# A change to a kernel

A Trainium2 kernel in raw Bass. Each change is traced through the code before it is run; then its result is given, and at the end why.

## The inputs

From the reference program:

~~~python
D_MODEL = 1024
BATCH = 1
SEQ = 512
DEPTH = 2
CTX_LEN = 256
GRID_W = 64
POOL_WINDOWS = (2, 4, 8, 16)
POOL_GROUPS = len(POOL_WINDOWS)
POOL_GROUP_DIM = D_MODEL // 8
POOL_DIM = POOL_GROUPS * POOL_GROUP_DIM
MLA_HEADS = 8
QK_NOPE = 64
QK_ROPE = 32
V_DIM = 64
Q_LORA = D_MODEL // 4
KV_LORA = D_MODEL // 8
QK_DIM = QK_NOPE + QK_ROPE
KV_OFF = POOL_DIM + Q_LORA
MIX_IN = POOL_DIM + Q_LORA + KV_LORA + QK_ROPE
MIX_OUT = POOL_DIM + MLA_HEADS * V_DIM
ROPE_THETA = 10000.0
Q_BLOCK = 128
CONV_WIDTH = 31
N_EXPERTS = 16
EXPERT_FF = D_MODEL
CAPACITY_FACTOR = 2
EPS = 1e-6
N_EVEN = (DEPTH + 1) // 2
N_ODD = DEPTH // 2
kernel_name = "hybrid_pool_mla_conformer_ecmoe_dit"
_drawn_inputs = setup_inputs
def setup_inputs(seed: int = 0) -> dict:
    key = jax.random.key(seed)
    ks = jax.random.split(key, 32)
    nrm = lambda k, shape, s: jax.random.normal(k, shape, jnp.float32) * s
    D, L = D_MODEL, DEPTH
    return {
        "x": nrm(ks[0], (BATCH, SEQ, D), 1.0),
        "c": nrm(ks[1], (BATCH, D), 1.0),
        "ctx": nrm(ks[2], (BATCH, CTX_LEN, D), 1.0),
        "c_ctx": nrm(ks[3], (D,), 1.0),
        "ada_w": nrm(ks[4], (L, D, 6 * D), 0.5 * D ** -0.5),
        "ada_b": nrm(ks[5], (L, 6 * D), 0.02),
        "norm1_g": 1.0 + nrm(ks[6], (L, D), 0.02),
        "norm2_g": 1.0 + nrm(ks[7], (L, D), 0.02),
        "mix_w_in": nrm(ks[8], (N_EVEN, D, MIX_IN), D ** -0.5),
        "pool_w": nrm(ks[9], (N_EVEN, POOL_GROUPS, POOL_GROUP_DIM, POOL_GROUP_DIM), POOL_GROUP_DIM ** -0.5),
        "pool_scale": 1.0 + nrm(ks[10], (N_EVEN, POOL_DIM), 0.1),
        "q_norm_g": 1.0 + nrm(ks[11], (N_EVEN, Q_LORA), 0.02),
        "kv_norm_g": 1.0 + nrm(ks[12], (N_EVEN, KV_LORA), 0.02),
        "w_uq": nrm(ks[13], (N_EVEN, Q_LORA, MLA_HEADS * QK_DIM), Q_LORA ** -0.5),
        "w_ukv": nrm(ks[14], (N_EVEN, KV_LORA, MLA_HEADS * (QK_NOPE + V_DIM)), KV_LORA ** -0.5),
        "mix_w_out": nrm(ks[15], (N_EVEN, MIX_OUT, D), MIX_OUT ** -0.5),
        "conv_w_pw1": nrm(ks[16], (N_ODD, D, 2 * D), D ** -0.5),
        "conv_b_pw1": nrm(ks[17], (N_ODD, 2 * D), 0.02),
        "conv_w_dw": nrm(ks[18], (N_ODD, CONV_WIDTH, D), CONV_WIDTH ** -0.5),
        "conv_b_dw": nrm(ks[19], (N_ODD, D), 0.02),
        "conv_ln_g": 1.0 + nrm(ks[20], (N_ODD, D), 0.02),
        "conv_ln_b": nrm(ks[21], (N_ODD, D), 0.02),
        "conv_w_pw2": nrm(ks[22], (N_ODD, D, D), D ** -0.5),
        "conv_b_pw2": nrm(ks[23], (N_ODD, D), 0.02),
        "router_w": nrm(ks[24], (L, D, N_EXPERTS), D ** -0.5),
        "exp_wg": nrm(ks[25], (L, N_EXPERTS, D, EXPERT_FF), D ** -0.5),
        "exp_wu": nrm(ks[26], (L, N_EXPERTS, D, EXPERT_FF), D ** -0.5),
        "exp_wd": nrm(ks[27], (L, N_EXPERTS, EXPERT_FF, D), EXPERT_FF ** -0.5),
        "final_g": 1.0 + nrm(ks[28], (D,), 0.02),
    }
def setup_inputs(seed=0):
    import zlib
    import numpy as np
    out = dict(_drawn_inputs(seed))
    spreads = {}
    factors = {'ctx': 6.266,
     'c_ctx': 2.984,
     'norm1_g': 8.0,
     'norm2_g': 6.322,
     'q_norm_g': 8.0,
     'kv_norm_g': 8.0,
     'conv_b_pw1': 28.027,
     'conv_b_dw': 26.583,
     'conv_ln_g': 37.239,
     'conv_ln_b': 53.746,
     'conv_b_pw2': 28.82,
     'final_g': 7.479}
    for name, (base, spread) in spreads.items():
        noise = np.random.default_rng([zlib.crc32(name.encode()), seed]).standard_normal(out[name].shape)
        drawn = base * np.exp(spread * noise) if base else spread * noise
        out[name] = __import__('jax').numpy.asarray(drawn.astype(out[name].dtype))
    for name, factor in factors.items():
        out[name] = (out[name] * factor).astype(out[name].dtype)
    return out
~~~

## The kernel

This version passes the check below. Parts that the changes do not touch are left out, as marked.

~~~python
import concourse.bass as bass
from concourse import mybir
from contextlib import ExitStack
D = 1024
N = 512
NCTX = 256
T = N // 128
CT = NCTX // 128
KT = T + CT
K8 = D // 128
HEADS = 8
NOPE = 64
# ... lines 13 to 21 left out
CONVW = 31
HALO = CONVW // 2
EXPERTS = 16
PAIRS = EXPERTS // 2
CAP = 2 * N // EXPERTS
SCALE = float(QK) ** -0.5
EPS = 1e-6
SLOTS = 6
# ... lines 30 to 38 stand in the diff
    o += [("cT", (k,), "VS"[k % 2]) for k in range(K8 // 2)]
    o += [("xT", (k,), "VS"[k % 2]) for k in range(K8)]
    o += [("zlat", (4,), "V"), ("zlat", (5,), "V"), ("zlat", (0,), "V"), ("latT", (4,), "S"),
          ("zpool", (0,), "S"), ("latT", (5,), "S"), ("zlat", (1,), "V"), ("latT", (0,), "S"),
          ("zpool", (1,), "S"), ("zlat", (2,), "V"), ("latT", (1,), "S"), ("zpool", (2,), "S"),
          ("zlat", (3,), "V"), ("latT", (2,), "S"), ("zpool", (3,), "S"), ("latT", (3,), "S")]
# ... lines 45 to 54 stand in the diff
        o += [(kind, (t, 0), "V")]
        if t:
            o += [("hT", (t - 1, 0), "V"), ("hT", (t - 1, 1), "S")]
# ... lines 58 to 88 stand in the diff
PLACES = {(n >= IN_L1, kind, args): n for n, (kind, args, _) in enumerate(ITEMS)}
def place(layer, kind, *args):
# ... lines 91 to 126 stand in the diff
    def __call__(self, ins):
        self.n += 1
        ins.then_inc(self.sem, 1)
        self.eng.wait_ge(self.sem, self.n)
def build(nc, x_in, c_in, ctx_in, cctx_in, ada_w, ada_b, norm1_g, norm2_g, mix_w_in, pool_w, pool_scale,
# ... lines 132 to 138 left out
    with stack:
        def sb(name, shape):
            return stack.enter_context(nc.sbuf_tensor(name, shape, fp32))
        def sem(name):
            return stack.enter_context(nc.semaphore(name))
# ... lines 144 to 146 left out
        hT = sb("hT", [128, K8, N])
        consts = sb("consts", [128, 128 + 64 + 2])
        ident, iota, pick = consts[:, 0:128], consts[:, 128:192], consts[:, 192:194]
        ones = sb("ones", [128, 128])
# ... lines 151 to 153 left out
        cond = sb("cond", [128, K8, 32])
# ... lines 155 to 159 left out
        g1_row = sb("g1_row", [128, D])
        g2_row = sb("g2_row", [128, D])
        dwT = sb("dwT", [128, K8, CONVW])
# ... lines 163 to 172 left out
        ARENA = 11450
        arena = sb("arena", [128, ARENA])
# ... lines 175 to 189 left out
        cut = carver(0)
# ... lines 191 to 208 left out
        exps = cut(2, KT * 128)
        exps_flat = exps.rearrange("p a b -> p (a b)")
# ... lines 211 to 217 stand in the diff
        pT = hT_flat[:, 4 * N:4 * N + 2 * KT * 128].rearrange("p (a b) -> p a b", a=2)
        diffT = hT_flat[:, 4 * N:6 * N].rearrange("p (a b) -> p a b", a=2)
# ... lines 220 to 222 left out
        cut = carver(0)
# ... lines 224 to 232 left out
        cut = carver(ROUTE)
        aff = cut(T, EXPERTS)
        shifted = cut(T, EXPERTS)
        slot_of = cut(T, EXPERTS)
        aff_cols = cut(3, T)
        top8 = cut(8)
        cut = carver(0)
# ... lines 240 to 246 stand in the diff
        tap_diag = cut(2, PE_TAPS, 128)
        sig = cut(2, N)
        ln_sq = cut(2, N)
        odd_taps = cut(2, N)
        shift = cut(N)
# ... lines 252 to 259 stand in the diff
        slot_in = [sem(f"slot_in{q}") for q in range(SLOTS)]
        moe_used = sem("moe_used")
        ones_set, cond_ready, filled, drained_v, drained_s = map(
            sem, ("ones_set", "cond_ready", "filled", "drained_v", "drained_s"))
        drained = {"V": drained_v, "S": drained_s}
        v_chain, s_chain, p_chain = sem("v_chain"), sem("s_chain"), sem("p_chain")
        ssq_ready, rstd_ready, xn_ready, x_updated = map(sem, ("ssq_ready", "rstd_ready", "xn_ready", "x_updated"))
        cols_ready, diag_ready = sem("cols_ready"), sem("diag_ready")
# ... lines 268 to 270 left out
        max_step, scores_ready, bias_ready, exp_done, pT_ready, pT_drained, o_ready, recip_done, o_done = map(
            sem, ("max_step", "scores_ready", "bias_ready", "exp_done", "pT_ready", "pT_drained", "o_ready", "recip_done",
                  "o_done"))
        aff_exp_done, aff_ready, slots_ready = map(
            sem, ("aff_exp_done", "aff_ready", "slots_ready"))
        onehot_built, xs_filled, xs_drained_v, xs_drained_s, gT_filled, gT_drained = map(
            sem, ("onehot_built", "xs_filled", "xs_drained_v", "xs_drained_s", "gT_filled", "gT_drained"))
# ... lines 278 to 284 stand in the diff
            sem, ("ln_root_done", "scaled", "swish_done", "bias_in", "bias_added"))
        final_in, out_ready, out_done = sem("final_in"), sem("out_ready"), sem("out_done")
        block = stack.enter_context(nc.Block())
        NORM = {("n1", 0): 0, "ctx": 4, ("n2", 0): 6, ("n1", 1): 10, ("n2", 1): 14, "final": 18}
        def column(v):
            return v.rearrange("(p k) -> p k", k=K8)
        def slot(g):
            return ring[:, g % SLOTS, :]
        @block.sync
        def _(sp):
            sp.dma_start(cond_raw[:, 0, :], column(c_in[0, :])).then_inc(cond_in, 16)
            sp.dma_start(cond_raw[:, 1, :], column(cctx_in)).then_inc(cond_in, 16)
            sp.dma_start(consts[:, :], small_tab).then_inc(consts_in, 16)
            sp.dma_start(x[:, :, :], x_in[0, :, :].rearrange("(t p) d -> p t d", p=128)).then_inc(x_arrived, 16)
# ... lines 299 to 309 stand in the diff
                assert len(parts) == 1 + (g in TWO_DMAS)
                if g >= SLOTS:
                    slot_free(g)
# ... lines 313 to 319 stand in the diff
            at = 0
            for v in (b_pw1[0, :], b_dw[0, :], ln_g[0, :], ln_b[0, :], pool_scale[0, :], q_norm_g[0, :], kv_norm_g[0, :]):
                n = v.shape[0] // 128
                sp.dma_start(vec_rows[at:at + n, :], v.rearrange("(c p) -> c p", p=128)).then_inc(params_in, 16)
# ... lines 324 to 338 left out
            sp.dma_start(rope_q, rope_tab[:, 0:N]).then_inc(attn_w_in, 16)
            sp.dma_start(rope_k.rearrange("p a t r -> p (a t r)"), rope_tab[:, N:N + 2 * T * ROPE])\
              .then_inc(attn_w_in, 16)
            sp.dma_start(uq, w_uq[0, :, :].rearrange("(k p) n -> p k n", p=128)).then_inc(attn_w_in, 16)
            sp.dma_start(ukv, w_ukv[0, :, :]).then_inc(attn_w_in, 16)
# ... lines 344 to 358 stand in the diff
                    w = (exp_wg, exp_wu, exp_wd)[q // 4]
                    src = w[l, :, :, :].rearrange("(g e) (p k) n -> g p e (k n)", e=2, k=K8)
# ... lines 361 to 363 left out
                    else:
                        sp.wait_ge(moe_used, j * 12 + (MOE_GRANULES * l + q - SLOTS + 1))
                    sp.dma_start(ring[:, s, :].rearrange("p (e n) -> p e n", e=2),
                                 src[j, :, :, 2 * D * (q % 4):2 * D * (q % 4 + 1)]).then_inc(slot_in[s], 16)
# ... lines 368 to 370 left out
            for q in range(4):
                g = G_PW1 + q
# ... lines 373 to 382 stand in the diff
            for t in range(T):
                sp.wait_ge(out_ready, t + 1)
                sp.dma_start(out[0, t * 128:(t + 1) * 128, :], xn[:, t, :]).then_inc(out_done, 16)
            sp.wait_ge(out_done, 16 * T)
        @block.tensor
        def _(pe):
# ... lines 389 to 392 left out
            def drained_through(n, engines="VS"):
                for e in engines:
                    if drains(e, n):
                        pe.wait_ge(drained[e], drains(e, n))
# ... lines 397 to 408 left out
            def moments(c):
                pe.wait_ge(centred, c + 1)
                nc.tensor.matmul(PS[:, 6, :], one_dth[:, :], conv[:, c, :], start=c == 0, stop=c == K8 - 1)
                pe.wait_ge(sq_ready, c + 1)
                last = nc.tensor.matmul(PS[:, 7, :], one_dth[:, :], ln_sq[:, c % 2, :], start=c == 0, stop=c == K8 - 1)
                if c < K8 - 1:
                    last.then_inc(moments_added, 1)
                return last
            def fill(n):
# ... lines 418 to 420 left out
                if n >= NB and n not in (len(L0), IN_L1):
                    e = ITEMS[n - NB][2]
                    pe.wait_ge(drained[e], drains(e, n - NB))
                B = PS[:, bank, :]
                if kind == "params":
                    pe.wait_ge(consts_in, 16)
                    pe.wait_ge(params_in, 16 * 8)
                    for c in range(K8):
# ... lines 429 to 447 stand in the diff
                        for t in range(T):
# ... lines 449 to 463 left out
                elif kind == "latT":
                    t = args[0]
                    pe.wait_ge(drained_v, drains("V", place(0, "zlat", t)))
                    row = lat[:, LAT_ORDER.index(t) % 2, :]
# ... lines 468 to 489 left out
                elif kind == "value":
                    kt = args[0]
                    drained_through(place(0, "latT", 3), "S")
                    pe.wait_ge(attn_w_in, 16 * 4)
                    w = ukv.rearrange("p (h e) -> p h e", h=HEADS)[:, :, NOPE:NOPE + VD]
                    last = nc.tensor.matmul(B, kvT[:, kt * 128:(kt + 1) * 128], w, start=True, stop=True)
# ... lines 496 to 502 stand in the diff
                    pe.wait_ge(o_done, UNITS)
                    for t in range(T):
                        last = transpose(B[:, t * 128:(t + 1) * 128], o_heads[:, t, args[0] * 128:(args[0] + 1) * 128])
                elif kind == "mix":
                    t, half = args
                    drained_through(place(0, "oT", 3))
                    wait_granule(G_MIXOUT)
# ... lines 510 to 513 left out
                elif kind in ("hT", "h1T"):
                    t, half = args
# ... lines 516 to 534 left out
                elif kind in ("pwg", "pwa"):
# ... lines 536 to 540 left out
                    for k in range(K8):
                        last = nc.tensor.matmul(B, w[:, k, int(kind == "pwg"), (c % 2) * 128:(c % 2) * 128 + 128],
                                                hT[:, k, :], start=k == 0, stop=k == K8 - 1)
                elif kind == "taps":
# ... lines 545 to 556 stand in the diff
                elif kind == "moments":
                    moments(K8 - 2)
                    last = moments(K8 - 1)
                elif kind == "pw2":
                    t, half = args
                    wait_granule(G_PW2)
# ... lines 563 to 572 left out
            S = [PS[:, 2 * b:2 * b + 2, :].rearrange("p a b -> p (a b)") for b in range(2)]
# ... lines 574 to 702 left out
        def _(act_e):
            sc = nc.scalar
            chain = Chain(act_e, s_chain)
            def square(m, source, junk):
                sc.activation(junk, source, ACT.Square, accum_out=ssq[:, m:m + 1]).then_inc(ssq_ready, 1)
            def drain(n):
# ... lines 709 to 726 left out
                    return
                if kind in ("mix", "pw2") and args[1] == 1:
                    t = args[0]
                    act_e.wait_ge(x_updated, 8 * l + 2 * t + 2)
                    m = NORM[("n2", l)] + t
                    square(m, x[:, t, :], xn[:, t, :])
                    return
                if kind == "logit":
                    t = args[0]
                    act_e.wait_ge(drained_v, drains("V", n))
# ... lines 737 to 744 stand in the diff
                    sc.activation(ln_sq[:, c % 2, :], conv[:, c, :], ACT.Square).then_inc(sq_ready, 1)
                if kind == "moments":
                    act_e.wait_ge(drained_v, drains("V", n))
                    sc.activation(ln_rstd, ln_rstd, ACT.Sqrt).then_inc(ln_root_done, 1)
                    for t in range(T):
                        act_e.wait_ge(scaled, t + 1)
# ... lines 751 to 786 left out
                elif kind == "row":
                    s, half = args
                    row = (g1_row if s == 2 else g2_row)[:, :].rearrange("p (n k) -> p k n", k=K8)
# ... lines 790 to 792 left out
                elif kind in ("hT", "h1T"):
# ... lines 794 to 800 stand in the diff
                                             ACT.Identity, bias=cols[:, l, 3 * norm, 0, k:k + 1],
                                             scale=amp[:, l, norm, 0, k:k + 1])
                elif kind == "affT":
                    last = sc.activation(affT[0:EXPERTS, :], B[0:EXPERTS, :], ACT.Copy)
                elif kind == "pwg":
                    c = args[0]
                    if c >= 2:
                        act_e.wait_ge(drained_v, drains("V", place(1, "pwa", c - 2)))
                    last = sc.activation(sig[:, c % 2, :], B, ACT.Sigmoid, bias=g_bias[:, c:c + 1])
                last.then_inc(drained_s, 1)
            act_e.wait_ge(cond_in, 32)
            for v in range(2):
                sc.activation(cond[:, :, 16 * v:16 * v + 16], cond_raw[:, v, :].unsqueeze(2).to_broadcast([128, K8, 16]),
                              ACT.Silu).then_inc(cond_ready, 1)
            act_e.wait_ge(x_arrived, 16)
            for t in range(T):
                square(t, x[:, t, :], xn[:, t, :])
            act_e.wait_ge(ctx_arrived, 16)
# ... lines 819 to 822 left out
            S = [PS[:, 2 * b:2 * b + 2, :].rearrange("p a b -> p (a b)") for b in range(2)]
# ... lines 824 to 872 left out
            def mixture(l):
# ... lines 874 to 876 left out
                pair(l, PAIRS - 1, False)
            mixture(0)
# ... lines 879 to 884 stand in the diff
            act_e.wait_ge(x_updated, 16)
            act_e.dma_start(g1_row[:, :], final_g.unsqueeze(0).to_broadcast([128, D])).then_inc(final_in, 16)
            mixture(1)
            for t in range(T):
                act_e.wait_ge(scat_added, 16 * PAIRS - 8 + 2 * t + 2)
                square(NORM["final"] + t, x[:, t, :], xn[:, t, :])
        @block.vector
# ... lines 892 to 898 stand in the diff
            def amplitude(l, norm, samples=1):
                for i in range(samples):
                    last = v.scalar_tensor_tensor(amp[:, l, norm, i, :], cols[:, l, 3 * norm + 1, i, :], 1.0,
                                                  ng[:, l, norm, :], ALU.add, ALU.mult)
                return last
            def section(l, s, bank_ap):
# ... lines 905 to 911 stand in the diff
                tmp = ada_rows[:, half, :]
                v.tensor_tensor(tmp, B, g1_row[:, half * N:(half + 1) * N], ALU.mult).then_inc(drained_v, 1)
                dve.wait_ge(drained_v, drains("V", place(l, "pw2" if l else "mix", t, half)))
                if l:
# ... lines 916 to 936 stand in the diff
                for r in range(CAP // 8):
                    chain(v.max(top8[0:EXPERTS, :], src))
# ... lines 939 to 946 left out
            def drain(n):
# ... lines 948 to 961 left out
                elif kind == "sel":
# ... lines 963 to 965 left out
                    if s in (1, 4):
                        chain(section(0, s, B[:, 0:16]))
                        amplitude(0, s // 3, 2).then_inc(drained_v, 1)
                    else:
                        section(0, s, B[:, 0:16]).then_inc(drained_v, 1)
                    dve.wait_ge(drained_v, drains("V", n))
# ... lines 972 to 979 stand in the diff
                        k = 2 * args[0] + j if i else args[0]
                        dst, src = (hcT[:, k, :], B[:, j * NCTX:(j + 1) * NCTX]) if i else (hT[:, k, :], B)
                        last = v.tensor_scalar(dst, src, amp[:, 0, 0, i, k:k + 1], cols[:, 0, 0, i, k:k + 1],
                                               ALU.mult, ALU.add)
                elif kind == "zlat":
                    t = args[0]
                    seq = LAT_ORDER.index(t)
                    row = lat[:, seq % 2, :]
# ... lines 988 to 1012 left out
                elif kind == "band":
                    if args[0] >= 2:
                        dve.wait_ge(filled, place(0, "poolw", args[0] - 2) + 1)
                    last = v.tensor_copy(diffT[:, args[0] % 2, :], B)
                elif kind == "value":
                    last = v.tensor_copy(values[:, args[0], :], B)
# ... lines 1019 to 1029 stand in the diff
                    t, half = args
# ... lines 1031 to 1038 stand in the diff
                    norm = int(kind == "hT")
                    for i in range(4):
# ... lines 1041 to 1044 left out
                elif kind == "logit":
                    t = args[0]
                    chain(v.reduce_max(aff_cols[:, 0, t:t + 1], B[:, 0:EXPERTS], AX.X))
                    v.tensor_scalar(shifted[:, t, :], B[:, 0:EXPERTS], aff_cols[:, 0, t:t + 1], None, ALU.subtract)\
                     .then_inc(drained_v, 1)
# ... lines 1050 to 1052 left out
                    chain(v.reciprocal(aff_cols[:, 2, t:t + 1], aff_cols[:, 1, t:t + 1]))
                    v.tensor_scalar(aff[:, t, :], shifted[:, t, :], aff_cols[:, 2, t:t + 1], None, ALU.mult)\
# ... lines 1055 to 1061 stand in the diff
                    if c == 0:
                        dve.wait_ge(halo_set, 4)
                    if c >= 2:
                        dve.wait_ge(filled, place(1, "taps", c - 2) + 1)
                    v.scalar_tensor_tensor(u_pad[:, c % 2, HALO:HALO + N], B, a_bias[:, c:c + 1], sig[:, c % 2, :],
                                           ALU.add, ALU.mult).then_inc(drained_v, 1)
# ... lines 1068 to 1074 stand in the diff
                        if j == 0:
                            ins = v.tensor_scalar(to, u, dwT[:, c, 0:1], dw_bias[:, c:c + 1], ALU.mult, ALU.add)
# ... lines 1077 to 1095 stand in the diff
                    chain(v.tensor_copy(ln_mean, PS[:, 6, :]))
                    chain(v.tensor_tensor(shift, ln_mean, ln_mean, ALU.mult))
                    v.scalar_tensor_tensor(ln_rstd, PS[:, 7, :], EPS, shift, ALU.add, ALU.subtract)\
                     .then_inc(drained_v, 1)
# ... lines 1100 to 1118 left out
            S = [PS[:, 2 * b:2 * b + 2, :].rearrange("p a b -> p (a b)") for b in range(2)]
# ... lines 1120 to 1194 left out
            def mixture(l):
# ... lines 1196 to 1198 left out
                with dve.Fori(0, PAIRS - 1, 1) as j:
                    pair(l, j, True)
# ... lines 1201 to 1210 stand in the diff
                drain(n)
            dve.wait_ge(drained_v, drains("V", len(ITEMS) - 1))
# ... lines 1213 to 1220 left out
        def _(pool):
            p = nc.gpsimd
            chain = Chain(pool, p_chain)
# ... lines 1224 to 1254 left out
            for t in range(T):
                reciprocal_root(NORM[("n1", 1)] + t)
# ... lines 1257 to 1286 stand in the diff
                reciprocal_root(NORM["final"] + t)
_INS = ["x", "c", "ctx", "c_ctx", "ada_w", "ada_b", "norm1_g", "norm2_g", "mix_w_in", "pool_w", "pool_scale",
        "q_norm_g", "kv_norm_g", "w_uq", "w_ukv", "mix_w_out", "conv_w_pw1", "conv_b_pw1", "conv_w_dw", "conv_b_dw",
        "conv_ln_g", "conv_ln_b", "conv_w_pw2", "conv_b_pw2", "router_w", "exp_wg", "exp_wu", "exp_wd", "final_g"]
def tables():
# ... lines 1292 to 1309 left out
    band = np.zeros((128, 4, 5, 128), np.float32)
# ... lines 1311 to 1325 left out
    arrays, args = {}, []
# ... lines 1327 to 1333 left out
~~~

## The check

Each version is built for the chip and then run in the instruction-level simulator with its race detector on. The run must end, and the outputs must be finite and agree with the reference within bounds. A version can fail by a data race, a semaphore race, a deadlock, NaN or inf, wrong values, a read of memory that it has not written, or a refusal by the build. The simulator fills memory that was never written with NaN and refuses most reads of bytes that still belong to an earlier tile. The race detector takes semaphore waits and drains, with what follows from them, as order. Queue order serves between TensorE's matmuls and transposes, except in the row-tile case below; on another engine it does not order a compute instruction's write after an earlier compute instruction's read, whatever the distance. It also counts as data races, when nothing orders them, two engines on one PSUM bank and 32-partition quadrant, reads included; two matmuls from different row tiles of one tiling mode into one bank and quadrant; and two Pool instructions in which different Q7 cores both read or both write the same 16 partitions, the cores being counted from each operand's start partition. A wait on an engine's compute instruction covers its earlier compute instructions. Most reads of SBUF or PSUM bytes last written under another tensor's name are refused, padding included.

## Change 1, to the kernel above

~~~diff
--- before.py
+++ after.py
@@ -30,9 +30,12 @@
 SLOT_WORDS = 4096
 NB = 6
 VEC_ROWS = 5 * K8 + 4 + 2 + 1
-PE_TAPS = 5
+PE_TAPS = 4
+PE_TAPS_LAST = 14
 UNITS = HEADS * T
 LAT_ORDER = [4, 5, 0, 1, 2, 3]
+def conditioning(kind, s):
+    return [(kind, (2 * s,), "S"), (kind, (2 * s + 1,), "S"), ("sel" + kind[3:], (s,), "V")]
 def l0_items():
     o = [("params", (), "V"), ("ada", (0,), "S"), ("ada", (1,), "S"), ("sel", (0,), "V"),
          ("ada", (2,), "S"), ("ada", (3,), "S"), ("sel", (1,), "V")]
@@ -45,10 +48,9 @@
     o += [("band", (0,), "V"), ("band", (1,), "V"), ("poolw", (0,), "S"), ("poolw", (1,), "S"),
           ("band", (2,), "V"), ("band", (3,), "V"), ("poolw", (2,), "S"), ("poolw", (3,), "S")]
     o += [("value", (k,), "VS"[k % 2]) for k in range(KT)]
-    for s in range(2, 6):
-        o += [("ada", (2 * s,), "S"), ("ada", (2 * s + 1,), "S"), ("sel", (s,), "V")]
-    o += [("row", (2, 0), "S"), ("row", (2, 1), "V"), ("row", (5, 0), "S"), ("row", (5, 1), "V")]
-    return o
+    for s in range(2, 5):
+        o += conditioning("ada", s)
+    return o + [("row", (2, 0), "S"), ("row", (2, 1), "V")]
 def product_and_route(kind):
     o = []
     for t in range(T):
@@ -58,31 +60,28 @@
         o += [(kind, (t, 1), "V")]
         if t:
             o += [("logit", (t - 1,), "V")]
-        if kind == "mix" and t:
-            o += [("asum", (t - 1,), "V")]
-    o += [("hT", (T - 1, 0), "V"), ("hT", (T - 1, 1), "S"), ("logit", (T - 1,), "V")]
+    o += [("hT", (T - 1, 0), "V"), ("hT", (T - 1, 1), "S")]
     if kind == "mix":
-        o += [("asum", (T - 1,), "V")]
-    return o + [("affT", (), "S")]
+        o[-3:-3] = conditioning("ada", 5)
+        o += conditioning("ada1", 0)
+    o += [("logit", (T - 1,), "V"), ("affT", (), "S")]
+    o += conditioning("ada1", 1 if kind == "mix" else 5)
+    return o + [("slotT", (), "V"), ("row", (5, 0), "S"), ("row", (5, 1), "S")]
 def mix_items():
-    o = [("oT", (k,), "VS"[k % 2]) for k in range(4)] + product_and_route("mix")
-    for s in (4, 5):
-        o += [("ada1", (2 * s,), "S"), ("ada1", (2 * s + 1,), "S"), ("sel1", (s,), "V")]
-    return o + [("slotT", (), "V")]
+    return [("oT", (k,), "VS"[k % 2]) for k in range(4)] + product_and_route("mix")
 def conv_items():
     o = []
     for t in range(T):
         o += [("h1T", (t, 0), "V"), ("h1T", (t, 1), "S")]
-    o += [("row", (2, 0), "S"), ("row", (2, 1), "V"), ("row", (5, 0), "S"), ("row", (5, 1), "V")]
     for c in range(K8):
-        o += [("pwg", (c,), "S")]
+        o += [("pwg", (c,), "S"), ("pwa", (c,), "V")]
+        if c:
+            o += [("taps", (c - 1,), "V")]
         if c == 2:
             o += [("shift", (), "V")]
-        o += [("pwa", (c,), "V")]
-        if c:
-            o += [("taps", (c - 1,), "V")]
-    o += [("taps", (K8 - 1,), "V"), ("moments", (), "V")]
-    return o + product_and_route("pw2") + [("slotT", (), "V")]
+    o += [("taps", (K8 - 1,), "V")] + conditioning("ada1", 2) + [("row", (2, 0), "S"), ("row", (2, 1), "V")]
+    o += [("moments", (), "V")] + conditioning("ada1", 3) + conditioning("ada1", 4)
+    return o + product_and_route("pw2")
 L0, MIX, CONV = l0_items(), mix_items(), conv_items()
 ITEMS = L0 + MIX + CONV
 IN_L1 = len(L0) + len(MIX)
@@ -91,36 +90,32 @@
     return PLACES[(layer == 1, kind, args)]
 def drains(engine, through):
     return sum(e == engine for _, _, e in ITEMS[:through + 1])
-G_ADA = {b: b if b < 4 else b + 3 for b in range(12)}
-G_MIXIN = 4
-G_BAND = 6
-G_MIXOUT = 19
-G_ADA1 = {b: b + (15 if b < 4 else 17) for b in range(12)}
-G_MOE0 = 29
+ORDER = ([("ada", b) for b in range(4)] + [("mixin", 0), ("mixin", 1), ("band", 0)] + [("ada", b) for b in range(4, 10)]
+         + [("mixout", 0), ("mixout", 1), ("ada", 10), ("ada", 11)] + [("ada1", b) for b in range(4)]
+         + [("moe0", n) for n in range(12 * PAIRS)] + [("pw1", q) for q in range(4)]
+         + [("ada1", b) for b in range(4, 10)] + [("pw2", 0), ("pw2", 1), ("ada1", 10), ("ada1", 11)]
+         + [("moe1", n) for n in range(12 * PAIRS)])
+GRANULE = {name: g for g, name in enumerate(ORDER)}
+G_MIXIN, G_BAND, G_MIXOUT, G_PW1, G_PW2 = (GRANULE[(name, 0)] for name in ("mixin", "band", "mixout", "pw1", "pw2"))
+G_MOE = [GRANULE[("moe0", 0)], GRANULE[("moe1", 0)]]
 MOE_GRANULES = 12 * PAIRS
-G_PW1 = G_MOE0 + MOE_GRANULES
-G_PW2 = G_PW1 + 4
-G_MOE1 = G_PW2 + 2
-G_MOE = [G_MOE0, G_MOE1]
 TWO_DMAS = {G_BAND} | {G_PW1 + q for q in range(4)}
 def arrivals(g):
     return 16 * sum(1 + (n in TWO_DMAS) for n in range(g % SLOTS, g + 1, SLOTS))
 def last_use(g):
-    for b, n in G_ADA.items():
-        if n == g:
-            return place(0, "ada", b)
-    for b, n in G_ADA1.items():
-        if n == g:
-            return place(0, "ada1", b)
-    if g < G_BAND:
-        return place(0, "zpool", T - 1)
-    if g == G_BAND:
-        return place(0, "poolw", 3)
-    if g < G_MOE0:
-        return place(0, "mix", T - 1, 1)
-    if g < G_PW2:
-        return place(1, "pwa", 2 * (g - G_PW1) + 1)
-    return place(1, "pw2", T - 1, 1)
+    name, i = ORDER[g]
+    if name == "ada":
+        return place(0, "ada", i)
+    if name == "ada1":
+        return place(0 if i < 4 else 1, "ada1", i)
+    if name == "pw1":
+        return place(1, "pwa", 2 * i + 1)
+    return {"mixin": place(0, "zpool", T - 1), "band": place(0, "poolw", 3), "mixout": place(0, "mix", T - 1, 1),
+            "pw2": place(1, "pw2", T - 1, 1)}[name]
+def pe_taps(c):
+    return PE_TAPS_LAST if c == K8 - 1 else PE_TAPS
+def dve_steps(parity, c):
+    return sum((CONVW - pe_taps(i) + 1 - parity) // 2 for i in range(c))
 class Chain:
     def __init__(self, eng, sem):
         self.eng, self.sem, self.n = eng, sem, 0
@@ -211,7 +206,6 @@
         vec_rows = exps_flat[:, 1280:1408]
         lat_junk = exps_flat[:, 1024:1280]
         lat_junk2 = exps_flat[:, 1408:1536]
-        diag0 = exps_flat[:, 0:D].rearrange("p (k n) -> p k n", k=K8)
         catT = hT
         hT_flat = hT[:, :, :].rearrange("p a b -> p (a b)")
         xn_flat = xn[:, :, :].rearrange("p a b -> p (a b)")
@@ -240,7 +234,6 @@
         affT = cut(N)
         left = cut(N)
         running = cut(N)
-        ada_sums = arena[:, 2048:4096].rearrange("p (a b) -> p a b", a=2)
         cut = carver(0)
         u_pad = cut(2, N + 2 * HALO)
         conv = cut(K8, N)
@@ -252,8 +245,11 @@
         ln_mean = cut(N)
         ln_rstd = cut(N)
         assert ln_rstd.offset + N <= arena[:, ROUTE:].offset
-        diag1 = sig.rearrange("p a b -> p (a b)").rearrange("p (k n) -> p k n", k=K8)
-        bias_row = ln_sq.rearrange("p a b -> p (a b)")
+        bias_row = xn_flat[:, 2 * D:3 * D]
+        last_diag = xn_flat[:, 0:PE_TAPS_LAST * 128].rearrange("p (a b) -> p a b", a=PE_TAPS_LAST)
+        diags = {(0, 2): exps_flat[:, 0:D], (1, 2): xn_flat[:, 3 * D:4 * D], (0, 5): arena[:, 10000:10000 + D],
+                 (1, 5): arena[:, 10000:10000 + D]}
+        diags = {key: v.rearrange("p (k n) -> p k n", k=K8) for key, v in diags.items()}
         PS = stack.enter_context(nc.psum_tensor("PS", [128, 8, N], fp32))
         cond_in, x_arrived, ctx_arrived, consts_in, params_in, small_in, attn_w_in = map(
             sem, ("cond_in", "x_arrived", "ctx_arrived", "consts_in", "params_in", "small_in", "attn_w_in"))
@@ -278,7 +274,7 @@
         silu_done, act_done, aT_filled, aT_drained_v, aT_drained_s, y_done, scat_filled, scat_added = map(
             sem, ("silu_done", "act_done", "aT_filled", "aT_drained_v", "aT_drained_s", "y_done", "scat_filled",
                   "scat_added"))
-        ada1_summed, even_step, odd_step = map(sem, ("ada1_summed", "even_step", "odd_step"))
+        even_step, odd_step = sem("even_step"), sem("odd_step")
         halo_set, tap_diag_ready, conv_done, centred, sq_ready, moments_added = map(
             sem, ("halo_set", "tap_diag_ready", "conv_done", "centred", "sq_ready", "moments_added"))
         ln_root_done, scaled, swish_done, bias_in, bias_added = map(
@@ -299,11 +295,8 @@
             sp.dma_start(ctx_x, ctx_in[0, :, :].rearrange("(t p) d -> p t d", p=128)).then_inc(ctx_arrived, 16)
             def slot_free(g):
                 before = g - SLOTS
-                summed = [b for b in range(8) if G_ADA1[b] == before]
-                if summed:
-                    sp.wait_ge(ada1_summed, summed[0] + 1)
-                elif G_MOE0 <= before < G_PW1:
-                    sp.wait_ge(moe_used, before - G_MOE0 + 1)
+                if ORDER[before][0] == "moe0":
+                    sp.wait_ge(moe_used, ORDER[before][1] + 1)
                 else:
                     sp.wait_ge(filled, last_use(before) + 1)
             def load(g, parts):
@@ -313,7 +306,7 @@
                 for dst, src in parts:
                     sp.dma_start(dst, src).then_inc(slot_in[g % SLOTS], 16)
             def load_ada(l, b):
-                g = (G_ADA1 if l else G_ADA)[b]
+                g = GRANULE[("ada1" if l else "ada", b)]
                 load(g, [(slot(g).rearrange("p (k n) -> p k n", k=K8),
                           ada_w[l, :, b * N:(b + 1) * N].rearrange("(p k) n -> p k n", k=K8))])
             sp.dma_start(dw_rows[0:CONVW, :], w_dw[0, :, :]).then_inc(params_in, 16)
@@ -344,15 +337,15 @@
             load(G_BAND, [(slot(G_BAND)[:, 0:20 * 128], band_tab),
                           (slot(G_BAND)[:, 20 * 128:24 * 128].rearrange("p (g n) -> p g n", g=4),
                            pool_w[0, :, :, :].rearrange("g p n -> p g n"))])
-            for b in range(4, 12):
+            for b in range(4, 10):
                 load_ada(0, b)
-            for b in range(4):
-                load_ada(1, b)
             for h in range(2):
                 g = G_MIXOUT + h
                 load(g, [(slot(g).rearrange("p (k n) -> p k n", k=4),
                           mix_w_out[0, h * N:(h + 1) * N, :].rearrange("(k p) n -> p k n", p=128))])
-            for b in range(4, 12):
+            for b in (10, 11):
+                load_ada(0, b)
+            for b in range(4):
                 load_ada(1, b)
             def load_pair(l, j):
                 for q in range(12):
@@ -373,10 +366,14 @@
                 dst = slot(g).rearrange("p (k h c) -> p k h c", k=K8, h=2)
                 src = pw1[0, :, :].rearrange("(p k) (h q c) -> p k h q c", k=K8, h=2, q=4)
                 load(g, [(dst[:, :, h, :], src[:, :, h, q, :]) for h in range(2)])
+            for b in range(4, 10):
+                load_ada(1, b)
             for h in range(2):
                 g = G_PW2 + h
                 load(g, [(slot(g).rearrange("p (k n) -> p k n", k=4),
                           pw2[0, h * N:(h + 1) * N, :].rearrange("(k p) n -> p k n", p=128))])
+            for b in (10, 11):
+                load_ada(1, b)
             load_pair(1, 0)
             with sp.Fori(1, PAIRS, 1) as j:
                 load_pair(1, j)
@@ -429,19 +426,14 @@
                         transpose(B[:, c * CONVW:(c + 1) * CONVW], dw_rows[0:CONVW, c * 128:(c + 1) * 128], CONVW)
                     last = transpose(B[:, 256:256 + VEC_ROWS], vec_rows[0:VEC_ROWS, :], VEC_ROWS)
                 elif kind in ("ada", "ada1"):
-                    g = (G_ADA if kind == "ada" else G_ADA1)[args[0]]
+                    g = GRANULE[(kind, args[0])]
                     pe.wait_ge(cond_ready, 2)
                     wait_granule(g)
                     w = slot(g).rearrange("p (k n) -> p k n", k=K8)
                     last = ada_block(w, bank)
                 elif kind in ("sel", "sel1"):
-                    drained_through(place(0, "ada" if kind == "sel" else "ada1", 2 * args[0] + 1), "S")
+                    drained_through(n - 1, "S")
                     last = ada_select(bank)
-                elif kind == "asum":
-                    pe.wait_ge(ada1_summed, 2 * args[0] + 2)
-                    for k in range(K8):
-                        last = nc.tensor.matmul(B[:, 2 * k:2 * k + 2], ada_sums[:, args[0] % 2, k::K8], ones[:, 0:2],
-                                                start=True, stop=True)
                 elif kind in ("xT", "cT"):
                     pe.wait_ge(xn_ready, 6)
                     if kind == "xT":
@@ -496,7 +488,7 @@
                 elif kind == "row":
                     s, half = args
                     pe.wait_ge(diag_ready, 2 * l + (1 if s == 2 else 2))
-                    diag = diag1 if l else diag0
+                    diag = diags[(int(l), s)]
                     last = nc.tensor.matmul(B, ones[:, :], diag[:, 4 * half:4 * half + 4, :].rearrange("p a b -> p (a b)"),
                                             start=True, stop=True)
                 elif kind == "oT":
@@ -545,12 +537,13 @@
                     c = args[0]
                     pe.wait_ge(drained_v, drains("V", place(1, "pwa", c)))
                     pe.wait_ge(tap_diag_ready, c + 1)
-                    if c >= 2:
-                        moments(c - 2)
-                    for i in range(PE_TAPS):
-                        j = CONVW - PE_TAPS + i
-                        last = nc.tensor.matmul(B, tap_diag[:, c % 2, i, :], u_pad[:, c % 2, j:j + N],
-                                                start=i == 0, stop=i == PE_TAPS - 1)
+                    for b in {3: (0, 1)}.get(c, (c - 2,) if c > 3 else ()):
+                        moments(b)
+                    many = pe_taps(c)
+                    for i in range(many):
+                        j = CONVW - many + i
+                        w = last_diag[:, i, :] if c == K8 - 1 else tap_diag[:, c % 2, i, :]
+                        last = nc.tensor.matmul(B, w, u_pad[:, c % 2, j:j + N], start=i == 0, stop=i == many - 1)
                 elif kind == "shift":
                     pe.wait_ge(conv_done, 1)
                     last = nc.tensor.matmul(B, ones[:, :], conv[:, 0, :], start=True, stop=True)
@@ -737,8 +730,10 @@
                     sc.activation(shifted[:, t, :], shifted[:, t, :], ACT.Exp, accum_out=aff_cols[:, 1, t:t + 1])\
                       .then_inc(aff_exp_done, 1)
                     return
-                if kind == "taps" and args[0] or kind == "moments":
-                    c = args[0] - 1 if kind == "taps" else K8 - 1
+                ready = {("taps", 2): (0, 1), "moments": (K8 - 1,)}.get(kind if kind == "moments" else (kind, *args), ())
+                if kind == "taps" and args[0] > 2:
+                    ready = (args[0] - 1,)
+                for c in ready:
                     act_e.wait_ge(centred, c + 1)
                     if c >= 2:
                         act_e.wait_ge(moments_added, c - 1)
@@ -794,7 +789,7 @@
                     t, half = args
                     norm = int(kind == "hT")
                     if l:
-                        act_e.wait_ge(cols_ready, 1)
+                        act_e.wait_ge(cols_ready, 1 + norm)
                     for i in range(4):
                         k = 4 * half + i
                         last = sc.activation(hT[:, k, t * 128:(t + 1) * 128], B[:, i * 128:(i + 1) * 128],
@@ -879,6 +874,7 @@
             for t in range(T):
                 act_e.wait_ge(scat_added, 8 * PAIRS - 8 + 2 * t + 2)
                 square(NORM[("n1", 1)] + t, x[:, t, :], xn[:, t, :])
+            act_e.wait_ge(filled, place(1, "h1T", T - 1, 1) + 1)
             act_e.dma_start(bias_row, b_pw2[0, :].unsqueeze(0).to_broadcast([128, D])).then_inc(bias_in, 16)
             for n in range(IN_L1, len(ITEMS)):
                 drain(n)
@@ -892,7 +888,6 @@
         def _(dve):
             v = nc.vector
             chain = Chain(dve, v_chain)
-            STEPS = ((CONVW - PE_TAPS + 1) // 2, (CONVW - PE_TAPS) // 2)
             def normalise(m, dst, src):
                 dve.wait_ge(rstd_ready, m + 1)
                 v.tensor_scalar(dst, src, rstd[:, m:m + 1], None, ALU.mult).then_inc(xn_ready, 1)
@@ -905,7 +900,7 @@
                 return v.tensor_tensor(cols[:, l, s, :, :], bank_ap.rearrange("p (k v) -> p v k", v=2),
                                        ada_bias[:, l, s, :].unsqueeze(1).to_broadcast([128, 2, K8]), ALU.add)
             def make_diag(l, s):
-                v.tensor_tensor(diag1 if l else diag0, ident.unsqueeze(1).to_broadcast([128, K8, 128]),
+                v.tensor_tensor(diags[(l, s)], ident.unsqueeze(1).to_broadcast([128, K8, 128]),
                                 cols[:, l, s, 0, :].unsqueeze(2).to_broadcast([128, K8, 128]), ALU.mult)\
                  .then_inc(diag_ready, 1)
             def residual(l, t, half, B):
@@ -916,21 +911,6 @@
                     dve.wait_ge(bias_added, t + 1)
                 v.tensor_tensor(x[:, t, half * N:(half + 1) * N], x[:, t, half * N:(half + 1) * N], tmp, ALU.add)\
                  .then_inc(x_updated, 1)
-            def sum_ada(b):
-                g = G_ADA1[b]
-                dve.wait_ge(slot_in[g % SLOTS], arrivals(g))
-                if b >= 4:
-                    dve.wait_ge(filled, place(0, "asum", b // 2 - 2) + 1)
-                acc = ada_sums[:, (b // 2) % 2, (b % 2) * N:(b % 2 + 1) * N]
-                w = slot(g).rearrange("p (k n) -> p k n", k=K8)
-                for k in range(K8):
-                    if k == 0:
-                        ins = v.tensor_scalar(acc, w[:, 0, :], cond[:, 0, 0:1], None, ALU.mult)
-                    else:
-                        ins = v.scalar_tensor_tensor(acc, w[:, k, :], cond[:, k, 0:1], acc, ALU.mult, ALU.add)
-                    if k < K8 - 1:
-                        chain(ins)
-                ins.then_inc(ada1_summed, 1)
             def choose(l):
                 dve.wait_ge(drained_s, drains("S", place(l, "affT")))
                 src = affT[0:EXPERTS, :]
@@ -972,8 +952,16 @@
                     if s == 2:
                         make_diag(0, 2)
                     return
-                elif kind in ("asum", "sel1"):
-                    last = section(1, args[0], B[:, 0:16])
+                elif kind == "sel1":
+                    s = args[0]
+                    section(1, s, B[:, 0:16]).then_inc(drained_v, 1)
+                    dve.wait_ge(drained_v, drains("V", n))
+                    if s == 2:
+                        make_diag(1, 2)
+                    if s == 4:
+                        amplitude(1, 1).then_inc(cols_ready, 1)
+                        dve.wait_ge(cols_ready, 2)
+                    return
                 elif kind in ("xT", "cT"):
                     i = int(kind == "cT")
                     for j in range(1 + i):
@@ -1019,11 +1007,7 @@
                 elif kind == "row":
                     s, half = args
                     row = (g1_row if s == 2 else g2_row)[:, :].rearrange("p (n k) -> p k n", k=K8)
-                    v.tensor_copy(row[:, 4 * half:4 * half + 4, :], B.rearrange("p (k n) -> p k n", k=4))\
-                     .then_inc(drained_v, 1)
-                    if s == 2:
-                        make_diag(l, 5)
-                    return
+                    last = v.tensor_copy(row[:, 4 * half:4 * half + 4, :], B.rearrange("p (k n) -> p k n", k=4))
                 elif kind == "oT":
                     last = v.tensor_copy(catT[:, 4 + args[0], :], B)
                 elif kind in ("mix", "pw2"):
@@ -1031,8 +1015,6 @@
                     residual(l, t, half, B)
                     if half and t == 0:
                         normalise(NORM[("n2", l)], xn[:, 0, :], x[:, 0, :])
-                    if l == 0:
-                        sum_ada(2 * t + half)
                     return
                 elif kind in ("hT", "h1T"):
                     t, half = args
@@ -1055,7 +1037,9 @@
                      .then_inc(aff_ready, 1)
                     return
                 elif kind == "slotT":
-                    last = v.tensor_copy(slot_of.rearrange("p a b -> p (a b)"), B[:, 0:T * EXPERTS])
+                    v.tensor_copy(slot_of.rearrange("p a b -> p (a b)"), B[:, 0:T * EXPERTS]).then_inc(drained_v, 1)
+                    make_diag(l, 5)
+                    return
                 elif kind == "pwa":
                     c = args[0]
                     dve.wait_ge(drained_s, drains("S", place(1, "pwg", c)))
@@ -1068,7 +1052,7 @@
                     dve.wait_ge(drained_v, drains("V", n))
                     if c > 1:
                         dve.wait_ge(conv_done, c - 1)
-                    for j in range(CONVW - PE_TAPS):
+                    for j in range(CONVW - pe_taps(c)):
                         to = (conv[:, c, :], odd_taps[:, c % 2, :])[j % 2]
                         step = (even_step, odd_step)[j % 2]
                         u = u_pad[:, c % 2, j:j + N]
@@ -1077,19 +1061,14 @@
                         elif j == 1:
                             ins = v.tensor_scalar(to, u, dwT[:, c, 1:2], None, ALU.mult)
                         else:
-                            dve.wait_ge(step, c * STEPS[j % 2] + j // 2)
+                            dve.wait_ge(step, dve_steps(j % 2, c) + j // 2)
                             ins = v.scalar_tensor_tensor(to, u, dwT[:, c, j:j + 1], to, ALU.mult, ALU.add)
                         ins.then_inc(step, 1)
                     return
                 elif kind == "taps":
                     c = args[0]
-                    dve.wait_ge(odd_step, (c + 1) * STEPS[1])
-                    v.tensor_tensor(odd_taps[:, c % 2, :], odd_taps[:, c % 2, :], B, ALU.add).then_inc(drained_v, 1)
-                    dve.wait_ge(drained_v, drains("V", n))
-                    dve.wait_ge(even_step, (c + 1) * STEPS[0])
-                    v.tensor_tensor(conv[:, c, :], conv[:, c, :], odd_taps[:, c % 2, :], ALU.add)\
-                     .then_inc(conv_done, 1)
-                    return
+                    dve.wait_ge(odd_step, dve_steps(1, c + 1))
+                    last = v.tensor_tensor(odd_taps[:, c % 2, :], odd_taps[:, c % 2, :], B, ALU.add)
                 elif kind == "shift":
                     last = v.tensor_scalar(shift, B, 1.0 / 128, None, ALU.mult)
                 elif kind == "moments":
@@ -1201,10 +1180,8 @@
                 pair(l, PAIRS - 1, False)
             dve.wait_ge(drained_v, drains("V", IN_L1 - 1))
             mixture(0)
-            amplitude(1, 0)
-            amplitude(1, 1).then_inc(cols_ready, 1)
+            amplitude(1, 0).then_inc(cols_ready, 1)
             dve.wait_ge(cols_ready, 1)
-            make_diag(1, 2)
             for t in range(T):
                 normalise(NORM[("n1", 1)] + t, xn[:, t, :], x[:, t, :])
             for n in range(IN_L1, len(ITEMS)):
@@ -1257,30 +1234,42 @@
             for b in range(2):
                 for a in (0, HALO + N):
                     p.memset(u_pad[:, b, a:a + HALO], 0.0).then_inc(halo_set, 1)
-            pool.wait_ge(filled, place(1, "row", 5, 1) + 1)
+            pool.wait_ge(filled, place(1, "h1T", T - 1, 1) + 1)
+            def whole(c):
+                pool.wait_ge(drained_v, drains("V", place(1, "taps", c)))
+                pool.wait_ge(even_step, dve_steps(0, c + 1))
+                p.tensor_tensor(conv[:, c, :], conv[:, c, :], odd_taps[:, c % 2, :], ALU.add).then_inc(conv_done, 1)
+                pool.wait_ge(conv_done, c + 1)
             def centre(c):
                 pool.wait_ge(drained_v, drains("V", place(1, "shift")))
-                pool.wait_ge(conv_done, c + 1)
                 p.tensor_tensor(conv[:, c, :], conv[:, c, :], shift, ALU.subtract).then_inc(centred, 1)
-            for c in range(K8):
-                if c >= 2:
+            for c in [K8 - 1] + list(range(K8 - 1)):
+                many = pe_taps(c)
+                if 2 <= c < K8 - 1:
                     pool.wait_ge(filled, place(1, "taps", c - 2) + 1)
-                for i in range(PE_TAPS):
-                    j = CONVW - PE_TAPS + i
-                    last = p.tensor_scalar(tap_diag[:, c % 2, i, :], ident, dwT[:, c, j:j + 1], None, ALU.mult)
+                for i in range(many):
+                    j = CONVW - many + i
+                    w = last_diag[:, i, :] if c == K8 - 1 else tap_diag[:, c % 2, i, :]
+                    last = p.tensor_scalar(w, ident, dwT[:, c, j:j + 1], None, ALU.mult)
                 last.then_inc(tap_diag_ready, 1)
-                if c >= 3:
-                    centre(c - 3)
-                if c == 1:
-                    pool.wait_ge(bias_in, 16)
-                    pool.wait_ge(drained_s, drains("S", place(1, "row", 2, 0)))
-                    pool.wait_ge(drained_v, drains("V", place(1, "row", 2, 1)))
-                    chain(p.tensor_tensor(bias_row, bias_row, g1_row[:, :], ALU.mult))
-                    pool.wait_ge(xn_ready, NORM[("n1", 1)] + T)
-                    for t in range(T):
-                        p.tensor_tensor(x[:, t, :], x[:, t, :], bias_row, ALU.add).then_inc(bias_added, 1)
-            for c in range(K8 - 3, K8):
-                centre(c)
+                if 2 <= c < K8 - 1:
+                    whole(c - 2)
+                if c == 3:
+                    centre(0)
+                if 3 <= c < K8 - 1:
+                    centre(c - 2)
+            whole(K8 - 3)
+            centre(K8 - 3)
+            whole(K8 - 2)
+            centre(K8 - 2)
+            whole(K8 - 1)
+            centre(K8 - 1)
+            pool.wait_ge(bias_in, 16)
+            pool.wait_ge(drained_s, drains("S", place(1, "row", 2, 0)))
+            pool.wait_ge(drained_v, drains("V", place(1, "row", 2, 1)))
+            chain(p.tensor_tensor(bias_row, bias_row, g1_row[:, :], ALU.mult))
+            for t in range(T):
+                p.tensor_tensor(x[:, t, :], x[:, t, :], bias_row, ALU.add).then_inc(bias_added, 1)
             for t in range(T):
                 reciprocal_root(NORM[("n2", 1)] + t)
             for t in range(T):
~~~

### Trace

1. Hunks in order.
 - Constants: `PE_TAPS` 5 to 4, `PE_TAPS_LAST = 14`, helper `conditioning`.
 - `l0_items`: section 5 and all "row" items but (2, *) leave L0. `product_and_route`: "asum" gone, "ada" 5 and "ada1" 0 inserted, then "ada1" 1 or 5, slotT and the row 5 items. `conv_items`: pwa directly follows pwg, "ada1" 2, 3, 4 placed near "moments".
 - `ORDER`/`GRANULE` replace the G_ tables. `last_use` has a new body; `pe_taps` and `dve_steps` are new.
 - SBUF views: `bias_row`, `last_diag` and `diags` in xn, exps and arena. `ada_sums` is gone.
 - Semaphore `ada1_summed` is gone. Sync: load order and `slot_free`.
 - PE: granule, sel wait, diag, taps and moments. ACT: squares for `ready`, `cols_ready` 1 + norm, wait before the `bias_row` DMA.
 - DVE: `sum_ada` gone, sel1, row, slotT, taps. Pool: the order in which diagonals are built, `whole`, `centre`, and the bias adds later.

2. Ring order. Does the load order match `ORDER`? Sync loads ada 0-3, mixin, band, ada 4-9, mixout 0-1, ada 10-11, ada1 0-3, then moe0, which gives 4+3+6+2+2+4 = 21, so `G_MOE[0]` = 21. PE consumes ada 4-9 in L0, mixout in mix, ada 10-11 after mix (3, 1) (`o[-3:-3]` lands before logit 2), then ada1 0-1, and ada1 2-3 after affT. Layer 1: pw1, ada1 4-9, pw2, ada1 10-11, the same order as the items. `last_use` of ada1 takes layer 0 for i < 4, which matches. This closes.

3. sel. `drained_through(n - 1, "S")`: item n-1 is the second block of the section, drained by S. The count covers both blocks.

4. `last_diag` is xn_flat[0:1792], that is tiles 0 and 1. Pool writes it after `pool.wait_ge(filled, place(1, "h1T", T - 1, 1) + 1)`, when PE has finished its reads of xn. The next writes of those tiles (n2 normalise and squares) follow pw2, which PE fills after taps 7. Closed.

5. `bias_row` is xn tile 2. Could ACT's square of tile 2 overwrite it while Pool still reads it for `x[:, 3, :]`? The residual of tile 2 waits only for `bias_added` 3. But DVE normalises tile 0 first, waiting for `rstd_ready`, which Pool raises after all four adds. ACT's wait on `x_updated` follows that. `diags[(1, 2)]` is tile 3, written after h1T is drained and read by row before pw2. Both are ordered.

6. `diags[(*, 5)]` is arena 10000 to 11024. The conv views now end at 1084+4096+1024*4+512*3 = 10812, and with five taps they ended at 11068, so by the assert ROUTE is at least 11068 and slot_of lies above. The written moment is after slotT, when the conv views are dead. The layer 0 users of that range are in left-out lines, so this part cannot be decided.

7. DVE step counts. c < 7: 27 taps, 14 even and 13 odd; c = 7: 17, which gives 9 and 8. `dve_steps(0, c)` = 14c and `dve_steps(1, c)` = 13c for c up to 7; at 8 they are 107 and 99. The counts agree with the loop increments. Reuse of `odd_taps[c % 2]`: DVE waits `conv_done` c-1, which is `whole(c-2)`. Closed.

8. Deadlock among Pool, PE, ACT and DVE? Pool at c=3 needs filled taps 1 and drained taps 1, then does centre 0 and centre 1. PE taps 3 does moments 0 and 1 with `centred` 2. PE taps 7 does moments 5 with `centred` 6, given after `whole(5)`, which needs taps 5 drained. ACT squares 0 and 1 at item taps 2, square c-1 at taps c, and 7 at moments, with `moments_added` 6 from taps 7. No cycle.

9. `tap_diag_ready`. Pool now runs `for c in [K8 - 1] + list(range(K8 - 1)):` and raises `last.then_inc(tap_diag_ready, 1)` once per trip. The values are: 1 after diagonal 7, 2 after diagonal 0, 3 after diagonal 1, 4 after diagonal 2, and 8 after diagonal 6. PE still has `pe.wait_ge(tap_diag_ready, c + 1)`. For c=7 the wait for 8 is enough. For taps 0 the wait for 1 is met by `last_diag` alone; for taps 1 the wait for 2 is met by diagonal 0.

10. Does another wait close taps c? For c >= 3, moments waits `centred` c (from 2 at c=3: `centre(1)` runs in trip 3 after diagonal 3; `centre(2)` in trip 4 after diagonal 4). Step 8's numbers fit: PE taps c waits `centred` c-1, raised in trip c. Those are closed. For c=2, item shift precedes taps 2 on PE and waits `conv_done` 1, raised by `whole(0)` in trip 2 after diagonal 2. Closed too.

11. Correction to step 10: the phrase "`centred` c" should read c-1; at c=3 it is 2, at c=4 it is 3. The conclusion stands.

12. For c=0 the PE items before it are pwg 0, pwa 0, pwg 1, pwa 1. The waits of taps 0 are `drained_v` of pwa 0 and the bank wait. DVE pwa 0 waits `halo_set` 4, which Pool raises before the diagonals, and ACT's sigmoid. pwa 1 adds nothing from Pool: `conv_done` is awaited only for c > 1. So no path leads from Pool's four writes of `tap_diag[:, 0, i, :]` to PE's matmuls reading them. The same holds for `tap_diag[:, 1]` at taps 1: shift comes only after taps 1, and DVE pwa 2's conv step waits `conv_done` 1 but the drain of pwa 2 does not.

13. What would the run show? The 32 matmuls before taps 0 may well let Pool finish its diagonals first, so values may be right on this schedule. The order is still not given by any semaphore, and the engines have separate instruction streams (Trainium skill, "Trainium Architecture — The Big Picture": unsynchronised access to one memory is a hazard). The increments all come from Pool in order, so the semaphore itself is not racing.

14. Weighing: the decided fault is the unordered Pool write and PE read of `tap_diag` for taps 0 and 1, present on every schedule as far as order goes. The forecast is a data race report; the layer 0 use of arena 10000 is a lesser unknown.

Verdict before the run: it fails with a data race (chance of passing: 4 in 100).

### Result

The version deadlocked.

~~~text
DeadlockException: Deadlock detected!
simulate(): machine quiescent with 17 timeline(s) still parked — deadlock:
  core 0 I-2068: parked on SemWait { wait: SyncWait { sync_type: semaphore, id: 118, ant_name: Some("drained_s"), wait_mode: sem_ge_imm, wait_value: Some(50), wait_reg: None }, receive_overhead_ns: 12 }
  core 0 I-226: parked on SemWait { wait: SyncWait { sync_type: semaphore, id: 116, ant_name: Some("filled"), wait_mode: sem_ge_imm, wait_value: Some(109), wait_reg: None }, receive_overhead_ns: 0 }
  core 0 I-3618: parked on SemWait { wait: SyncWait { sync_type: semaphore, id: 116, ant_name: Some("filled"), wait_mode: sem_ge_imm, wait_value: Some(105), wait_reg: None }, receive_overhead_ns: 4 }
  core 0 I-4607: parked on SemWait { wait: SyncWait { sync_type: semaphore, id: 116, ant_name: Some("filled"), wait_mode: sem_ge_imm, wait_value: Some(107), wait_reg: None }, receive_overhead_ns: 11 }
  core 0 I-5702: parked on SemWait { wait: SyncWait { sync_type: semaphore, id: 116, ant_name: Some("filled"), wait_mode: sem_ge_imm, wait_value: Some(105), wait_reg: None }, receive_overhead_ns: 35 }
[cut]
~~~

## Trying a fix

With 60 items in L0 and 37 in MIX, `IN_L1` is 97 and the h1T items are 97 to 104. By the order of the blocks I-3618 is ACT, at the new `act_e.wait_ge(filled, place(1, "h1T", T - 1, 1) + 1)`, which is 105. I-2068 is PE, before item 104: with `NB = 6` it needs item 98, ACT's 50th drain. ACT drains it only after that wait, a cycle. I-5702 (Pool, 105), I-4607 (DVE, 107, pwa 0) and I-226 (sync, 109, pwa 1) follow from it; the print is cut after them. The DMA into `bias_row` must stay behind h1T's reads, so it belongs after ACT's drain of item 104. Steps 9 and 12 found a separate fault, the early `tap_diag_ready` count, mended too.

~~~diff
--- before.py
+++ after.py
@@ -537,5 +537,5 @@
                     c = args[0]
                     pe.wait_ge(drained_v, drains("V", place(1, "pwa", c)))
-                    pe.wait_ge(tap_diag_ready, c + 1)
+                    pe.wait_ge(tap_diag_ready, min(c + 2, K8))
                     for b in {3: (0, 1)}.get(c, (c - 2,) if c > 3 else ()):
                         moments(b)
@@ -875,8 +875,9 @@
                 act_e.wait_ge(scat_added, 8 * PAIRS - 8 + 2 * t + 2)
                 square(NORM[("n1", 1)] + t, x[:, t, :], xn[:, t, :])
-            act_e.wait_ge(filled, place(1, "h1T", T - 1, 1) + 1)
-            act_e.dma_start(bias_row, b_pw2[0, :].unsqueeze(0).to_broadcast([128, D])).then_inc(bias_in, 16)
             for n in range(IN_L1, len(ITEMS)):
                 drain(n)
+                if n == place(1, "h1T", T - 1, 1):
+                    act_e.wait_ge(filled, n + 1)
+                    act_e.dma_start(bias_row, b_pw2[0, :].unsqueeze(0).to_broadcast([128, D])).then_inc(bias_in, 16)
             act_e.wait_ge(x_updated, 16)
             act_e.dma_start(g1_row[:, :], final_g.unsqueeze(0).to_broadcast([128, D])).then_inc(final_in, 16)
~~~

ACT can now drain item 98, so PE fills 104 and the other waits open; the DMA still follows the reads of xn. Diagonal c below 7 raises `tap_diag_ready` to c + 2 and diagonal 6 to 8, so no new cycle arises. The deadlock may have hidden a race: `residual` uses `ada_rows`, which ACT's left-out drain of the moved ada blocks likely writes too, and arena 10000 to 11024 rests on left-out users. Passing is somewhat likelier than not. Chance of passing: 55 in 100.

The patched version passed the check.

The pass confirms that moving the DMA ends the cycle. The `tap_diag_ready` hunk was not tested alone, and nothing was run on a chip. The patch cures the fault. It gives up issuing the DMA before ACT's layer 1 drains. "must stay behind h1T's reads" asks too much: `bias_row = xn_flat[:, 2 * D:3 * D]` is tile 2, last read, likely, by item 102. The forecast's `ada_rows` race was a guess at left-out lines; none was reported.

## Why change 1 failed

An engine may await a fill before its drain loop only if that fill needs none of its own later drains. The rule comes from the code's semaphore arithmetic over six banks. Before the change, `bias_row` lay in `ln_sq`, and ACT issued its DMA without a wait on `filled`. A chip should hang on the same waits: the Trainium skill's "Debugging Trainium Hangs" names unsatisfiable waits as a cause of hangs.

The trace in hindsight. Step 8 asked about deadlock but began at the taps, and closed with "No cycle." Step 1 had listed the "wait before the `bias_row` DMA" on ACT, yet no later step tested it. Step 4 quoted only Pool's matching wait, which is harmless in itself because Pool drains no bank. The printed line `pe.wait_ge(drained[e], drains(e, n - NB))`, set against eight h1T items, was the one to test.

Steps 9 to 12 found a second, real fault: the count in `tap_diag_ready` does not cover the diagonals of taps 0 and 1. Building diagonal 7 first moved each other count up by one, and the patched version follows that with `min(c + 2, K8)`. Step 14 wrongly ranked this fault first: Pool also waits for all the h1T fills, so the failing run never reaches those writes. Step 10's "raised in trip c" is false at c = 7: `centred` 6 comes from `centre(K8 - 3)` after the loop, which is still after diagonal 7.

Step 5 holds: the `rstd_ready` path orders Pool's adds before ACT's square of tile 2. The patched version passed with no further wait there. It also passed with the arena range that step 6 left undecided.

To carry over. When a change puts a wait on a fill count before an engine's drain loop, check whether any fill that the count covers needs, through the bank rotation or another wait, a drain that comes later on that engine.
